# A change to a kernel

A Trainium2 kernel in Tile. Each change is traced through the code before it is run; then its result is given, and at the end why.

## The inputs

From the reference program:

~~~python
D_MODEL = 1024
BATCH = 1
SEQ = 128
DEPTH = 2
DEC_BATCH = 1
DEC_SEQ = 512
PAST_LEN = 128
N_GROUPS = 4
GROUP_W = D_MODEL // N_GROUPS
HEAD_DIM = 64
CONV_CH = GROUP_W
CONV_WIDTH = 3
SGU_W = GROUP_W
SGU_HEADS = SGU_W // HEAD_DIM
CHUNK = 128
MLA_HEADS = 4
MLA_NOPE = 64
MLA_ROPE = 32
MLA_V = GROUP_W // MLA_HEADS
MLA_Q_LORA = D_MODEL // 4
MLA_KV_LORA = D_MODEL // 8
SWA_HEADS = GROUP_W // HEAD_DIM
SWA_KV_HEADS = 2
SWA_GROUP = SWA_HEADS // SWA_KV_HEADS
SWA_WINDOW = 128
SWA_BLOCK = 128
Q_BLOCK = 128
MLP_HIDDEN = 4 * D_MODEL
GRID_W = 64
ROPE_THETA = 10000.0
EPS = 1e-6
N_MOD = 6
IN_COLS = 3 * CONV_CH + 2 * SGU_W + MLA_Q_LORA + MLA_KV_LORA + MLA_ROPE + (SWA_HEADS + 2 * SWA_KV_HEADS) * HEAD_DIM
MLA_SCALE = (MLA_NOPE + MLA_ROPE) ** -0.5
SWA_SCALE = HEAD_DIM ** -0.5
NEG_INF = -1e30
kernel_name = 'hybrid_flow_prefix_step'
~~~

The reference program's inputs, by name, type and shape:

~~~text
x_prompt: float32 [1, 128, 1024]
x_sample: float32 [1, 512, 1024]
cache_mla_ckv: float32 [1, 2, 128, 128]
cache_mla_kpe: float32 [1, 2, 128, 32]
cache_swa_k: float32 [1, 2, 128, 2, 64]
cache_swa_v: float32 [1, 2, 128, 2, 64]
c: float32 [1, 1024]
c_ctx: float32 [1024]
w_ada: float32 [2, 1024, 6144]
b_ada: float32 [2, 6144]
norm1: float32 [2, 1024]
norm2: float32 [2, 1024]
w_in: float32 [2, 1024, 2208]
conv_w: float32 [2, 3, 256]
sgu_norm: float32 [2, 256]
sgu_w: float32 [2, 4, 128, 128]
sgu_b: float32 [2, 4, 128]
mla_q_norm: float32 [2, 256]
mla_w_q_up: float32 [2, 256, 384]
mla_kv_norm: float32 [2, 128]
mla_w_kv_up: float32 [2, 128, 512]
swa_sink: float32 [2, 4]
w_out: float32 [2, 1024, 1024]
mlp_w1: float32 [2, 1024, 4096]
mlp_w2: float32 [2, 4096, 1024]
final_norm: float32 [1024]
~~~

## The kernel

This version passes the check below. Parts that the changes do not touch are left out, as marked.

~~~python
from contextlib import ExitStack
import numpy as np
import concourse.bass as bass
import concourse.tile as tile
from concourse import mybir
from concourse._compat import with_exitstack
from concourse.masks import make_identity
F32 = mybir.dt.float32
F32R = mybir.dt.float32r
BF16 = mybir.dt.bfloat16
AF = mybir.ActivationFunctionType
ALU = mybir.AluOpType
AX = mybir.AxisListType
PSUM = bass.MemoryType.PSUM
D = 1024
KT = 8
LAT = 512
CTX = 128
TOK = LAT + CTX
DEPTH = 2
HID = 4096
EPS = 1e-6
MLA_SCALE = 96 ** -0.5
SWA_SCALE = 0.125
GELU_C = 0.044715
K_FIRST = (0, 1, 2, 3, 6, 7, 4, 5)
NB = 4
C1 = ((1, 1),)
C2 = ((1, 1, 0), (1, 0, 0))
GELU_S = float(np.sqrt(2.0 / np.pi))
HALVES = ((0, 384), (384, 256))
REGIONS = (((0, 384, 0),), ((384, 128, 0), (512, 128, 1)))
U_SQ, U_SK, U_AC, U_AX, U_AB = 0, 2, 3, 5, 7
U_W1 = 9
U_W2 = 41
N_UNITS = 73
V_BADA, V_N1, V_N2, V_QN, V_CW, V_SB, V_END = 0, 48, 56, 64, 66, 72, 76
R_KV, R_SG, R_SINK, R_END = 0, 128, 384, 388
@with_exitstack
def step_kernel(ctx, tc, xT, wf, wt, wt3, wo1, wo2, wq, wkvs, wada, wnat, wnat2, vec, rows, fnorm, cvec, cache, kpec,
                masks, rope_s, rope_q, rope_k, o_y, o_ckv, o_kpe, o_k, o_v):
    nc = tc.nc
    const = ctx.enter_context(tc.tile_pool(name="const", bufs=1))
    lay = ctx.enter_context(tc.tile_pool(name="lay", bufs=1))
    pool_a = ctx.enter_context(tc.tile_pool(name="pa", bufs=12))
    pool_b = ctx.enter_context(tc.tile_pool(name="pb", bufs=6))
    pool_p = ctx.enter_context(tc.tile_pool(name="pp", bufs=5))
    pool_t = ctx.enter_context(tc.tile_pool(name="pt", bufs=3))
    rawp = ctx.enter_context(tc.tile_pool(name="raw", bufs=3))
    hlp = ctx.enter_context(tc.tile_pool(name="hl", bufs=4))
    t2 = ctx.enter_context(tc.tile_pool(name="t2", bufs=3))
    sm = ctx.enter_context(tc.tile_pool(name="sm", bufs=2))
    mm = ctx.enter_context(tc.tile_pool(name="mm", bufs=2, space=PSUM))
    fl = ctx.enter_context(tc.tile_pool(name="fl", bufs=2, space=PSUM))
    s2 = ctx.enter_context(tc.tile_pool(name="s2", bufs=2, space=PSUM))
    uid = [0]
    def nm(s):
        uid[0] += 1
        return f"{s}_{uid[0]}"
    turn = [0]
    def bank(s="bk", which=None):
        if which is None:
            which = turn[0]
            turn[0] ^= 1
        return (mm, fl)[which].tile([128, 512], F32, tag=("mm", "fl")[which], name=nm(s))
    def bank2(s="bk2"):
        return s2.tile([128, 2, 512], F32, tag="s2", name=nm(s))
    def ta(shape, s, dt=F32R):
        return pool_a.tile(shape, dt, tag="a", name=nm(s))
    def tb(shape, s, dt=F32R):
        return pool_b.tile(shape, dt, tag="b", name=nm(s))
    def tp(shape, s):
        return pool_p.tile(shape, F32, tag="p", name=nm(s))
    def tt(shape, s, dt=F32R):
        return pool_t.tile(shape, dt, tag="t", name=nm(s))
    def pair():
        return [ta([128, 2, TOK], "y") for _ in range(2)]
    def tmp2(shape, s):
        return t2.tile(shape, F32, tag="t2", name=nm(s))
    def f(ap):
        return ap.bitcast(F32)
    x = const.tile([128, KT, TOK], F32, name="x")
    cb = const.tile([128, 2, D], F32, name="cb")
    cs = const.tile([128, 2, KT], F32, name="cs")
    nc.sync.dma_start(out=cs, in_=cvec)
    vecs = []
    for l in range(DEPTH):
        vecs.append(const.tile([128, V_END], F32, name=f"vec{l}"))
    nc.sync.dma_start(out=vecs[0], in_=vec[0])
    for k in range(0, KT, 2):
        nc.scalar.dma_start(out=x[:, k:k + 2, :], in_=xT[:, k:k + 2, :])
    ident = const.tile([128, 128], F32, name="ident")
    make_identity(nc, ident)
    ones = const.tile([128, 1], F32, name="ones")
    nc.vector.memset(ones, 1.0)
    mhalf = const.tile([128, 8], F32, name="mhalf")
    nc.gpsimd.memset(mhalf, -0.5)
    fn = const.tile([128, KT], F32, name="fn")
    msk = const.tile([128, 768], BF16, name="msk")
    rq = const.tile([128, TOK], F32, name="rq")
    def late_consts():
        wide = tt([128, 768], "wide", F32)
        nc.sync.dma_start(out=wide, in_=masks)
        nc.vector.tensor_copy(msk, wide)
        nc.sync.dma_start(out=vecs[1], in_=vec[1])
        nc.sync.dma_start(out=rq, in_=rope_q)
        nc.sync.dma_start(out=fn, in_=fnorm)
    ce = const.tile([128, 2, KT], F32, name="ce")
    nc.scalar.activation(ce, cs, AF.Exp, scale=-1.0)
    nc.vector.tensor_scalar_add(ce, ce, 1.0)
    nc.vector.reciprocal(ce, ce)
    nc.vector.tensor_mul(cs, cs, ce)
    def broadcast_c():
        for g in range(2):
            for j in range(2):
                ps = bank("cb")
                for i in range(4):
                    k = 4 * j + i
                    nc.tensor.matmul(ps[:, 128 * i:128 * (i + 1)], lhsT=cs[:, g, k:k + 1].to_broadcast([128, 128]),
                                     rhs=ident, start=True, stop=True)
                nc.scalar.copy(cb[:, g, 512 * j:512 * (j + 1)], ps)
    modt = [const.tile([128, 2, 48], F32, name=f"mod{l}") for l in range(DEPTH)]
    mods = [[modt[l][:, g, :] for g in range(2)] for l in range(DEPTH)]
    gains = [[[const.tile([128, KT], F32, name=f"gain{l}{g}{n}") for n in range(2)] for g in range(2)]
             for l in range(DEPTH)]
    def ada_tile(l, ct, pool=None):
        raw = pool([128, D], "adaw", F32) if pool else rawp.tile([128, D], F32, tag="raw", name=nm("adaw"))
        nc.sync.dma_start(out=raw, in_=wada[l, ct])
        junk = bank2("junk").rearrange("p a b -> p (a b)")
        for g in range(2):
            nc.vector.tensor_tensor_reduce(
                out=raw if g else junk, in0=raw, in1=cb[:, g, :], op0=ALU.mult, op1=ALU.add, scale=1.0,
                scalar=vecs[l][:, V_BADA + ct:V_BADA + ct + 1], accum_out=mods[l][g][:, ct:ct + 1])
        v, k = divmod(ct, KT)
        if v in (1, 4):
            gain(l, v // 4, k, 1)
    def gain(l, n, k, w):
        base, c0 = (V_N1, V_N2)[n], (KT, 4 * KT)[n] + k
        for g in range(2):
            nc.vector.scalar_tensor_tensor(
                out=gains[l][g][n][:, k:k + w], in0=mods[l][g][:, c0:c0 + w], scalar=1.0,
                in1=vecs[l][:, base + k:base + k + w], op0=ALU.add, op1=ALU.mult)
    class AdaRows:
        def __init__(self, k0, nk):
            self.k0, self.nk = k0, nk
            self.ps = bank2("adar") if nk == 4 else bank("adar").rearrange("p (v n) -> p v n", v=2)
        def step(self, k, raw):
            w = 128 * self.nk
            for v in range(2):
                nc.tensor.matmul(self.ps[0:2, v, :], lhsT=cs[:, :, k], rhs=raw[:, w * v:w * v + w],
                                 start=(k == 0 and (v == 0 or self.nk == 4)),
                                 stop=(k == KT - 1 and (v == 1 or self.nk == 4)))
        def finish(self):
            k0, nk = self.k0, self.nk
            r = ta([128, 2, 128 * nk], "adas", F32)
            nc.scalar.copy(r[0:2], self.ps[0:2])
            pt = bank("adat")
            for v in range(2):
                for k in range(nk):
                    c0 = 2 * (nk * v + k)
                    nc.tensor.transpose(pt[:, c0:c0 + 2], r[0:2, v, 128 * k:128 * k + 128], ident[0:2, 0:2])
            for v in range(2):
                c0 = KT * v + k0
                nc.vector.tensor_tensor(
                    out=modt[0][:, :, c0:c0 + nk].rearrange("p g k -> p k g"),
                    in0=pt[:, 2 * nk * v:2 * nk * (v + 1)].rearrange("p (k g) -> p k g", g=2),
                    in1=vecs[0][:, V_BADA + c0:V_BADA + c0 + nk].unsqueeze(2).to_broadcast([128, nk, 2]), op=ALU.add)
            gain(0, 0, k0, nk)
    def ada_stream():
        for v in range(2, 6):
            for k in range(KT):
                yield 0, v * KT + k
        for ct in range(48):
            yield 1, ct
    ada_it = ada_stream()
    def ada_steps(n, pool=None):
        for _ in range(n):
            t = next(ada_it, None)
            if t is not None:
                ada_tile(*t, pool)
    def load_unit(src, n=1024, pool=False):
        raw = rawp.tile([128, 1024], F32, tag="raw", name=nm("raw"))
        nc.sync.dma_start(out=raw[:, :n], in_=src)
        hl = hlp.tile([128, 2, 1024], F32R, tag="hl", name=nm("hl"))
        nc.scalar.copy(hl[:, 0, :n], raw[:, :n])
        (nc.gpsimd if pool else nc.vector).tensor_sub(hl[:, 1, :n], raw[:, :n], f(hl[:, 0, :n]))
        return hl
    def transpose(out, src):
        nc.tensor.transpose(out, src, ident)
    def mm3(out, lhs, rhs, start, stop):
        nc.tensor.matmul(out, lhsT=lhs[0], rhs=rhs[0], start=start, stop=False)
        nc.tensor.matmul(out, lhsT=lhs[0], rhs=rhs[1], start=False, stop=False)
        nc.tensor.matmul(out, lhsT=lhs[1], rhs=rhs[0], start=False, stop=stop)
    def split(h_out, l_out, src):
        nc.scalar.copy(h_out, src)
        nc.vector.tensor_sub(l_out, src, f(h_out))
    class Norm:
        def __init__(self):
            self.rb = None
            self.s = tp([128, TOK], "ss")
        def add(self, k, t0, n, pool=False):
            if k == 0:
                nc.scalar.activation(self.s[:, t0:t0 + n], x[:, k, t0:t0 + n], AF.Square)
                return
            sq = tmp2([128, 384], "sq")
            nc.scalar.activation(sq[:, :n], x[:, k, t0:t0 + n], AF.Square)
            (nc.gpsimd if pool else nc.vector).tensor_add(self.s[:, t0:t0 + n], self.s[:, t0:t0 + n], sq[:, :n])
        def start(self):
            for k in range(KT):
                for t0, n in HALVES:
                    self.add(k, t0, n)
            self.rb = tp([128, TOK], "rbs")
            for half in range(2):
                rb = self.rstd(half)
                t0, n = HALVES[half]
                nc.scalar.copy(self.rb[:, t0:t0 + n], rb[:, :n])
        def rstd(self, half):
            t0, n = HALVES[half]
            nt = n // 128
            two = bank2("rb")
            rb, ps = two[:, 0, :], two[:, 1, :]
            for i in range(nt):
                nc.tensor.matmul(ps[:, i:i + 1], lhsT=self.s[:, t0 + 128 * i:t0 + 128 * (i + 1)],
                                 rhs=ones, start=True, stop=True)
            st = sm.tile([128, 2, 4], F32, tag="nst", name=nm("nst"))
            nc.vector.tensor_scalar(out=st[:, 0, :nt], in0=ps[:, :nt], scalar1=1.0 / D, scalar2=EPS,
                                    op0=ALU.mult, op1=ALU.add)
            nc.gpsimd.tensor_tensor(out=st[:, 1, :nt], in0=st[:, 0, :nt], in1=mhalf[:, :nt], op=ALU.pow)
            for i in range(nt):
                nc.tensor.matmul(rb[:, 128 * i:128 * (i + 1)],
                                 lhsT=st[:, 1, i:i + 1].to_broadcast([128, 128]), rhs=ident,
                                 start=True, stop=True)
            return rb
    def first_modulate():
        h = [ta([128, 2, TOK], "h") for _ in range(KT)]
        ar = AdaRows(0, 4)
        norm = Norm()
        broadcast_c()
        norm.start()
        for k in range(KT):
            raw = (tb if k % 2 == 0 or k >= 6 else tt)([128, D], "adan", F32)
            nc.sync.dma_start(out=raw, in_=wnat[k])
            ar.step(k, raw)
        ts = [None] * KT
        for i in range(3):
            two = ta([128, 2, TOK], "xr", F32)
            ts[2 * i], ts[2 * i + 1] = two[:, 0, :], two[:, 1, :]
        ts[6], ts[7] = tp([128, TOK], "xr"), tp([128, TOK], "xr")
        for k in range(KT):
            nc.vector.tensor_mul(ts[k], x[:, k, :], norm.rb)
        ar.finish()
        for k in (6, 7):
            ada_tile(0, k, tb)
            ada_tile(0, KT + k, tb)
        ar = AdaRows(4, 2)
        for k in range(0, KT, 2):
            raw = tb([128, 2, 512], "adan", F32)
            nc.sync.dma_start(out=raw, in_=wnat2[:, k:k + 2, :])
            for i in range(2):
                ar.step(k + i, raw[:, i, :])
        ar.finish()
        for k in K_FIRST:
            t = ts[k]
            for t0, n, g in ((0, LAT, 0), (LAT, CTX, 1)):
                nc.scalar.activation(t[:, t0:t0 + n], t[:, t0:t0 + n], AF.Identity,
                                     scale=gains[0][g][0][:, k:k + 1], bias=mods[0][g][:, k:k + 1])
            nc.scalar.copy(h[k][:, 0, :], t)
            nc.vector.tensor_sub(h[k][:, 1, :], t, f(h[k][:, 0, :]))
        late_consts()
        return h
    class Modulate:
        def __init__(self, norm, l, which):
            self.norm, self.l, self.which, self.sh = norm, l, which, (0, 24)[which]
            self.h, self.rb = [None] * KT, [None] * 2
        def step(self, half, k):
            if half == 0:
                self.h[k] = ta([128, 2, TOK], "h")
            if k == 0:
                self.rb[half] = self.norm.rstd(half)
            b0 = HALVES[half][0]
            t = tmp2([128, 384], "mt")
            for t0, n, g in REGIONS[half]:
                o = t0 - b0
                nc.vector.scalar_tensor_tensor(
                    out=t[:, o:o + n], in0=x[:, k, t0:t0 + n], scalar=gains[self.l][g][self.which][:, k:k + 1],
                    in1=self.rb[half][:, o:o + n], op0=ALU.mult, op1=ALU.mult)
            for t0, n, g in REGIONS[half]:
                o = t0 - b0
                shift = mods[self.l][g][:, self.sh + k:self.sh + k + 1]
                hh = self.h[k][:, 0, t0:t0 + n]
                nc.scalar.activation(hh, t[:, o:o + n], AF.Identity, bias=shift)
                nc.vector.scalar_tensor_tensor(
                    out=self.h[k][:, 1, t0:t0 + n], in0=t[:, o:o + n], scalar=shift,
                    in1=f(hh), op0=ALU.add, op1=ALU.subtract)
    class Final:
        def __init__(self, norm):
            self.norm, self.rb, self.h = norm, [None] * 2, None
        def step(self, half, k):
            t0, n = HALVES[half]
            if k == 0:
                self.rb[half] = self.norm.rstd(half)
            if k % 2 == 0:
                self.y = ta([128, 2, 384], "yo", F32)
            nc.vector.scalar_tensor_tensor(out=self.y[:, k % 2, :n], in0=x[:, k, t0:t0 + n], scalar=fn[:, k:k + 1],
                                           in1=self.rb[half][:, :n], op0=ALU.mult, op1=ALU.mult)
            if k % 2:
                (nc.sync if k % 4 == 1 else nc.scalar).dma_start(out=o_y[:, k - 1:k + 1, t0:t0 + n],
                                                                 in_=self.y[:, :, :n])
    def act(h, k, t0, n):
        return h[k][:, 0, t0:t0 + n], h[k][:, 1, t0:t0 + n]
    def gate_add(ps, m, half, l, gate, norm):
        b0 = HALVES[half][0]
        for t0, n, g in REGIONS[half]:
            nc.vector.scalar_tensor_tensor(
                out=x[:, m, t0:t0 + n], in0=ps[:, t0 - b0:t0 - b0 + n],
                scalar=mods[l][g][:, gate + m:gate + m + 1], in1=x[:, m, t0:t0 + n],
                op0=ALU.mult, op1=ALU.add)
        if norm is not None:
            norm.add(m, *HALVES[half], m < 6)
    def layer(l, h, next_norm, nxt):
        vl = vecs[l]
        row = lay.tile([128, R_END], F32, tag="row", name=nm("row"))
        nc.sync.dma_start(out=row, in_=rows[l].partition_broadcast(128))
        nsink = lay.tile([128, 4], F32, tag="nsink", name=nm("nsink"))
        nc.vector.tensor_scalar_mul(nsink, row[:, R_SINK:R_SINK + 4], -1.0)
        sink = row[:, R_SINK:R_SINK + 4]
        def tm_block(srcs, kn, cols, evac):
            seq = (0, 1, 3, 2) if l == 0 else (0, 1, 2, 3)
            us = {i: load_unit(srcs[i], kn * cols, l == 0) for i in seq}
            ks = [i * kn + k for i in seq for k in range(kn)]
            if l == 0:
                ada_steps(4, tt)
            for tiles in ((0, 1, 2), (3, 4)):
                if len(tiles) == 3:
                    pss = {t: bank("tm") for t in tiles}
                else:
                    two = bank2("tm")
                    pss = {t: two[:, i, :] for i, t in enumerate(tiles)}
                for i in seq:
                    u = us[i]
                    for t in tiles:
                        for k in range(kn):
                            kk = i * kn + k
                            mm3(pss[t][:, :cols], act(h, kk, 128 * t, 128),
                                (u[:, 0, k * cols:(k + 1) * cols], u[:, 1, k * cols:(k + 1) * cols]),
                                kk == ks[0], kk == ks[-1])
                for t in tiles:
                    evac(t, pss[t])
        st = lay.tile([128, 3, 8], F32, tag="st", name=nm("st"))
        rstd = lay.tile([128, 3, 8], F32, tag="rstd", name=nm("rstd"))
        def tm_rstd(kind, tiles, width, pre=1.0):
            a, b = tiles[0], tiles[-1] + 1
            nc.vector.tensor_scalar(out=st[:, kind, a:b], in0=st[:, kind, a:b], scalar1=pre / width,
                                    scalar2=EPS, op0=ALU.mult, op1=ALU.add)
            nc.gpsimd.tensor_tensor(out=rstd[:, kind, a:b], in0=st[:, kind, a:b], in1=mhalf[:, a:b], op=ALU.pow)
        def sumsq(kind, t, src):
            junk = tmp2([128, 256], "junk")
            nc.scalar.activation(junk[:, :src.shape[-1]], src, AF.Square, accum_out=st[:, kind, t:t + 1])
        cq = tb([128, 5, 256], "cq", F32)
        ckp = tb([128, 1280], "ckp", F32)
        ckv = ckp[:, 0:640].rearrange("p (t d) -> p t d", t=5)
        kp = ckp[:, 640:1280].rearrange("p (t d) -> p t d", t=5)
        def evac_q(t, ps):
            nc.scalar.copy(cq[:, t, :], ps[:, :256])
            sumsq(0, t, ps[:, :256])
            nc.scalar.copy(kp[:, t, 0:32], ps[:, 256:288])
            if t in (2, 4):
                tiles = (0, 1, 2) if t == 2 else (3, 4)
# ... lines 369 to 389 left out
        def gelu2(out, ps):
            a = tmp2([128, 256], "ga")
            nc.scalar.activation(a, ps, AF.Square)
            nc.vector.scalar_tensor_tensor(out=a, in0=a, scalar=1.0 / GELU_C, in1=ps, op0=ALU.add, op1=ALU.mult)
            nc.scalar.activation(a, a, AF.Tanh, scale=GELU_S * GELU_C)
            nc.vector.scalar_tensor_tensor(out=out, in0=a, scalar=1.0, in1=ps, op0=ALU.add, op1=ALU.mult)
# ... lines 396 to 410 left out
        vctx = lay.tile([128, 128], F32, tag="vctx", name=nm("vctx"))
# ... lines 412 to 448 left out
        def next_unit():
            while fillers and len(loaded) < 2:
                src = fillers.pop(0)
                loaded.append(load_unit(src, src.shape[-1]))
            return loaded.pop(0)
# ... lines 454 to 467 left out
        def run(gen):
            for _ in gen:
                pass
# ... lines 471 to 475 left out
        xc = lay.tile([128, 3, 128], F32, tag="xc", name=nm("xc"))
# ... lines 477 to 497 left out
        def sgu_fm():
            for c in range(2):
                for t0, n in HALVES:
                    ps = bank("sgut", 1)
                    for i in range(n // 128):
                        transpose(ps[:, 128 * i:128 * (i + 1)], u_t[:, t0 // 128 + i, 128 * c:128 * (c + 1)])
                    yield
                    nc.scalar.activation(y_sgu[c][:, 0, t0:t0 + n], ps[:, :n], AF.Copy, scale=0.5)
                    nc.vector.scalar_tensor_tensor(
                        out=y_sgu[c][:, 1, t0:t0 + n], in0=ps[:, :n], scalar=0.5,
                        in1=f(y_sgu[c][:, 0, t0:t0 + n]), op0=ALU.mult, op1=ALU.subtract)
        y_conv = pair()
        cbuf = [None] * 4
        def conv_c(c):
            pc = yield from fm_tile()
            t, y = tt([128, TOK], "ct", F32), tp([128, TOK], "cy")
            cbuf[2 * c], cbuf[2 * c + 1] = t, y
            for (t0, n), ps in zip(HALVES, pc):
                nc.scalar.copy(t[:, t0:t0 + n], ps[:, :n])
        def conv_x(c):
            t, y = cbuf[2 * c], cbuf[2 * c + 1]
            px = yield from fm_tile()
            for (t0, n), ps in zip(HALVES, px):
                nc.vector.tensor_mul(t[:, t0:t0 + n], t[:, t0:t0 + n], ps[:, :n])
            w = vl[:, V_CW + 3 * c:V_CW + 3 * c + 3]
            nc.scalar.activation(y, t, AF.Copy, scale=w[:, 1:2])
            for a, b in ((0, LAT), (LAT, TOK)):
                nc.vector.scalar_tensor_tensor(out=y[:, a + 1:b], in0=t[:, a:b - 1], scalar=w[:, 0:1],
                                               in1=y[:, a + 1:b], op0=ALU.mult, op1=ALU.add)
                nc.vector.scalar_tensor_tensor(out=y[:, a:b - 1], in0=t[:, a + 1:b], scalar=w[:, 2:3],
                                               in1=y[:, a:b - 1], op0=ALU.mult, op1=ALU.add)
        def conv_b(c):
            y = cbuf[2 * c + 1]
            pb = yield from fm_tile()
            for (t0, n), ps in zip(HALVES, pb):
                nc.vector.tensor_mul(y[:, t0:t0 + n], y[:, t0:t0 + n], ps[:, :n])
            split(y_conv[c][:, 0, :], y_conv[c][:, 1, :], y)
        y_swa = pair()
        RNG = ((0, 3), (0, 4), (1, 4), (2, 3))
        MSK = (384, 128, 128, 0)
        ORDER = ((0, 1, 2, 3), (2, 3, 4, 1))
        def finish(pv, dst, kt, r0, q0, n):
            yt = tmp2([128, 256], "yt")
            r = slice(r0, r0 + 64)
            nc.scalar.copy(yt[0:64, :n], pv[64:128, :n])
            nc.vector.tensor_add(yt[r, :n], pv[0:64, :n], yt[0:64, :n])
            split(dst[kt][r, 0, q0:q0 + n], dst[kt][r, 1, q0:q0 + n], yt[r, :n])
        PS, PTS = {}, {}
        def swa_front(i):
# ... lines 547 to 549 left out
            S = bank2("S")
            P = PS[i] = [tp([128, 512], "P") for _ in range(2)]
            a = sm.tile([128, 4, 2], F32, tag="as", name=nm("as"))
# ... lines 553 to 572 left out
        def swa_back(i):
            hq, hf = divmod(i, 2)
            n, g = divmod(hq, 2)
            P = PS.pop(i)
            PT = [tt([128, 2, 2, 256], "PT") for _ in range(2)]
# ... lines 578 to 600 left out
        def ctx_softmax(S, P, snk):
            a = sm.tile([128, 4, 4], F32, tag="ac", name=nm("ac"))
# ... lines 603 to 620 left out
        def ctx_transpose(P):
            ps = bank("ptc", 0)
            for i in range(4):
                transpose(ps[:, 128 * i:128 * i + 128], P[:, i, :])
            nc.scalar.copy(P.rearrange("p a b -> p (a b)"), ps)
        def swa_ctx_front():
            S2 = bank2("sc")
            S = [S2[:, i // 2, 128 * (i % 2):128 * (i % 2) + 128] for i in range(4)]
            for hq in range(4):
                n, g = divmod(hq, 2)
                r = slice(64 * n, 64 * n + 64)
                nc.tensor.matmul(S[hq], lhsT=xc[r, g, :], rhs=xc[r, 2, :], start=True, stop=True)
            P = PS["ctx"] = tt([128, 4, 128], "pc", F32)
            ctx_softmax(S, P, True)
            yield
        def swa_ctx_back():
            P = PS.pop("ctx")
            ctx_transpose(P)
            yield
            pv = bank("pvc", 0).rearrange("p (n q) -> p n q", n=4)
            for hq in range(4):
                n, g = divmod(hq, 2)
                nc.tensor.matmul(pv[64 * g:64 * g + 64, n, :], lhsT=vctx[:, 64 * n:64 * n + 64],
                                 rhs=P[:, hq, :], start=True, stop=True)
            for n in range(2):
                split(y_swa[n][:, 0, LAT:], y_swa[n][:, 1, LAT:], pv[:, n, :])
        def out_tile(m, half, parts, nrm):
            t0, n = HALVES[half]
            ps = bank("out", 1)
            for i, (k, u, c0) in enumerate(parts):
                mm3(ps[:, :n], (u[:, 0, c0:c0 + 128], u[:, 1, c0:c0 + 128]), act(ys, k, t0, n),
                    i == 0, i == len(parts) - 1)
            gate_add(ps, m, half, l, 16, nrm)
        def parts1(u):
            return [(k, u, 128 * k) for k in range(6)]
        def out1(m):
            parts = parts1(next_unit())
            out_tile(m, 0, parts, None)
            if m < NB:
                yield
                out_tile(m, 1, parts, None)
            if l == 0 and m < 3:
                ada_steps(1)
# ... lines 664 to 678 left out
        ckx = lay.tile([128, 2, 128], F32R, tag="ckx", name=nm("ckx"))
        kx = lay.tile([128, 4, 128], F32, tag="kx", name=nm("kx"))
        qx = lay.tile([128, 4, 128], F32, tag="qx", name=nm("qx"))
        vm = [ta([128, 5, 2, 2, 64], "vm") for _ in range(2)]
        vmx = lay.tile([128, 256], F32, tag="vmx", name=nm("vmx"))
        kk = [tb([128, 2, TOK], "kk") for _ in range(2)]
        NOPE = (slice(0, 64), slice(64, 128))
        ROPE = (slice(64, 128), slice(0, 64))
# ... lines 687 to 767 left out
        def mla_front(i):
            hd, hf = divmod(i, 2)
            ke, qq = kk[hd % 2], qqs[hd]
            P = PS[i] = [tp([128, TOK], "Pm") for _ in range(2)]
            a = sm.tile([128, 4, 2], F32, tag="as", name=nm("as"))
            for j in range(2):
                c = 2 * hf + j
                S = bank2("S")
# ... lines 776 to 785 left out
        def mla_back(i):
            hd, hf = divmod(i, 2)
            P = PS.pop(i)
            PT = [tt([128, 2, 2, 256], "PTm") for _ in range(3)]
            for b in range(3):
                ps = bank("pt", 0)
                nk = 2 if b < 2 else 1
                for i in range(nk):
                    kt = 2 * b + i
                    for j in range(2):
                        transpose(ps[:, 256 * i + 128 * j:256 * i + 128 * j + 128],
                                  P[j][:, 128 * kt:128 * kt + 128])
                split(PT[b][:, 0, 0:nk].rearrange("p a b -> p (a b)"),
                      PT[b][:, 1, 0:nk].rearrange("p a b -> p (a b)"), ps[:, :256 * nk])
                if b:
                    yield
            pv = bank("pv", 0)
            seq = [(s, kt) for kt in range(4) for s in range(2)] + [(1, 4), (0, 4)]
            for z, (s, kt) in enumerate(seq):
                v = vm[hd // 2][:, kt, hd % 2]
                lhs = v.rearrange("p s d -> p (s d)") if s == 0 else v[:, 0, :]
                nc.tensor.matmul(pv[0:128 if s == 0 else 64, 0:256], lhsT=lhs, rhs=PT[kt // 2][:, s, kt % 2, :],
                                 start=(z == 0), stop=(z == len(seq) - 1))
            finish(pv, y_mla, hd // 2, 64 * (hd % 2), 256 * hf, 256)
        def mla_ctx_front():
            S = bank2("sc")[:, 0, :].rearrange("p (h k) -> p h k", h=4)
            for hd in range(4):
                nc.tensor.matmul(S[:, hd, :], lhsT=qx[:, hd, :], rhs=kx[:, hd, :], start=True, stop=True)
            P = PS["ctx"] = tp([128, 4, 128], "pc")
            ctx_softmax(S, P, False)
            yield
        def mla_ctx_back():
            P = PS.pop("ctx")
            ctx_transpose(P)
            yield
            pv = bank("pvc", 0).rearrange("p (n q) -> p n q", n=4)
            for hd in range(4):
                r0 = 64 * (hd % 2)
                nc.tensor.matmul(pv[r0:r0 + 64, hd // 2, :], lhsT=vmx[:, 64 * hd:64 * hd + 64],
                                 rhs=P[:, hd, :], start=True, stop=True)
            for n in range(2):
                split(y_mla[n][:, 0, LAT:], y_mla[n][:, 1, LAT:], pv[:, n, :])
        qqs = [None] * 4
        def q_pair(pair):
            for i in range(2):
                qqs[2 * pair + i] = (tb if pair == 0 else ta)([128, 2, LAT], "qq")
            yield from mla_q(pair, qqs[2 * pair:2 * pair + 2])
        y_mla = []
        def side():
            yield from qk(1)
            yield
            for c in range(2):
                yield from conv_c(c)
                yield
                yield from conv_x(c)
                yield
                yield from conv_b(c)
                yield
        def pairs(fronts, backs, fill, counts):
            run(fronts[0])
            for i, back in enumerate(backs):
                if i + 1 < len(fronts):
                    run(fronts[i + 1])
                n = counts[i % len(counts)]
                for z in range(len(n)):
                    for _ in range(n[z]):
                        next(fill, None)
                    next(back, None)
                run(back)
        def load_up():
            up["kv"] = load_unit(wkvs[l, :, 0:512], 512)
            up["q"] = load_unit(wq[l])
        run(qk(2))
        run(qk(0))
# ... lines 860 to 865 left out
        for piece in (mla_ckv(), mla_cq(), mla_kpe(), mla_k(0), q_pair(0), mla_v()):
            run(piece)
        y_mla.extend(tb([128, 2, TOK], "ymla") for _ in range(2))
        ys = y_conv + y_sgu + y_swa + y_mla
        def side2():
            for m in range(8):
                yield from out1(m)
                yield
        def second():
            run(mla_k(1))
            run(q_pair(1))
            yield from mla_front(4)
        s_ = side2()
        pairs([mla_front(i) for i in range(4)] + [second(), mla_front(5), mla_ctx_front(), mla_front(6), mla_front(7)],
              [mla_back(i) for i in range(6)] + [mla_ctx_back(), mla_back(6), mla_back(7)], s_, C2)
        run(s_)
        norm2 = Norm()
        mod = Modulate(norm2, l, 1)
        uo = [load_unit(wo2[l, i]) for i in range(2)]
        def parts2(m):
            return [(6 + k, uo[m // 4], 512 * k + 128 * (m % 4)) for k in range(2)]
        def out2(m, half, parts):
            out_tile(m, half, parts, norm2)
        for m in range(8):
            out2(m, 0, parts2(m))
        for m in range(NB):
            out2(m, 1, parts2(m))
        done = 0
        for m in range(NB, 8):
            out2(m, 1, parts1(load_unit(wo1[l, m], 768)) + parts2(m))
            while m > NB and done * (7 - NB) < 6 * (m - NB):
                mod.step(0, done)
                done += 1
        mod.step(0, 6)
        mod.step(0, 7)
        h2 = mod.h
        def mlp1_tile(u, ui, half):
            t0, n = HALVES[half]
            ps = bank("w1")
            for k in range(KT):
                mm3(ps[:, :n], (u[:, 0, 128 * k:128 * (k + 1)], u[:, 1, 128 * k:128 * (k + 1)]),
                    act(h2, k, t0, n), k == 0, k == KT - 1)
            r, q = tp([128, 384], "rr")[:, :n], tp([128, 384], "rq")[:, :n]
            hh = ui[:, 0, t0:t0 + n]
            nc.scalar.activation(r, ps[:, :n], AF.Relu)
            nc.gpsimd.tensor_mul(q, r, r)
            nc.scalar.activation(hh, r, AF.Square)
            nc.vector.tensor_sub(ui[:, 1, t0:t0 + n], q, f(hh))
        def mlp1(j):
            ut = [(ta if j % 2 == 0 else tb)([128, 2, TOK], "u") for _ in range(4)]
            if j == 0:
                us = [load_unit(wf[l, U_W1 + i], pool=True) for i in range(4)]
                for half in range(2):
                    for i in range(4):
                        mlp1_tile(us[i], ut[i], half)
                        if half == 0 and i == 0:
                            for k in range(KT):
                                mod.step(1, k)
            else:
                for i in range(4):
                    u = load_unit(wf[l, U_W1 + 4 * j + i])
                    for half in range(2):
                        mlp1_tile(u, ut[i], half)
                    if l == 0:
                        ada_steps(2 if j == 1 else 1)
            return ut
        def mlp2_tile(ut, u, m, half, nrm):
            t0, n = HALVES[half]
            ps = bank("w2")
            for k in range(4):
                c0 = 256 * k + 128 * (m % 2)
                mm3(ps[:, :n], (u[:, 0, c0:c0 + 128], u[:, 1, c0:c0 + 128]), act(ut, k, t0, n), k == 0, k == 3)
            gate_add(ps, m, half, l, 40, nrm)
        def mlp2(j, ut):
            if j < 7:
                for i in range(4):
                    u = load_unit(wf[l, U_W2 + 4 * j + i])
                    for m in (2 * i, 2 * i + 1):
                        for half in range(2):
                            mlp2_tile(ut, u, m, half, None)
                    if l == 0:
                        ada_steps(1)
            else:
                us = [load_unit(wf[l, U_W2 + 4 * j + i]) for i in range(4)]
                for m in range(8):
                    mlp2_tile(ut, us[m // 2], m, 0, next_norm)
                for m in range(8):
                    mlp2_tile(ut, us[m // 2], m, 1, next_norm)
                    if m >= 2:
                        nxt.step(0, m - 2)
                for half, k in ((0, 6), (0, 7)) + tuple((1, k) for k in range(KT)):
                    nxt.step(half, k)
        prev = mlp1(0)
        for j in range(8):
            cur = prev
            if j < 7:
                prev = mlp1(j + 1)
            mlp2(j, cur)
    h = first_modulate()
    for l in range(DEPTH):
        norm = Norm()
        nxt = Modulate(norm, l + 1, 0) if l + 1 < DEPTH else Final(norm)
        layer(l, h, norm, nxt)
        h = nxt.h
def _rope(dim):
    rows = LAT // 64
    row = np.repeat(np.arange(rows, dtype=np.float32), 64)
    col = np.tile(np.arange(64, dtype=np.float32), rows)
    half = dim // 2
    inv = (np.float32(10000.0) ** (-np.arange(0, half, 2, dtype=np.float32) / np.float32(half))).astype(np.float32)
    ar, ac = row[:, None] * inv[None], col[:, None] * inv[None]
    ang = np.concatenate([ar, ar, ac, ac], axis=-1)
    sign = np.ones(dim, np.float32)
    q = dim // 4
    sign[0:q] = -1
    sign[2 * q:3 * q] = -1
    return np.cos(ang).astype(np.float32), (np.sin(ang) * sign).astype(np.float32)
def _fm(v):
    return np.swapaxes(v.reshape(v.shape[:-1] + (-1, 128)), -1, -2)
def _units(w, kts, cols):
    return w.reshape(kts, 128, cols).transpose(1, 0, 2).reshape(128, kts * cols)
def _pack(inp):
    c = np.ascontiguousarray
    a = {}
    xx = np.concatenate([inp["x_sample"][0], inp["x_prompt"][0]], axis=0)
    a["xT"] = c(xx.T.reshape(KT, 128, TOK).transpose(1, 0, 2))
    w_in = inp["w_in"]
    ab, ac, ax, u, v, cq, ckv, kpe, sq, sk, sv = np.split(
        w_in, np.cumsum([256, 256, 256, 256, 256, 256, 128, 32, 256, 128]), axis=-1)
    wf = np.empty((DEPTH, N_UNITS, 128, 1024), np.float32)
    wt = np.empty((DEPTH, 2, 4, 128, 768), np.float32)
    wt3 = np.empty((DEPTH, 4, 128, 576), np.float32)
# ... lines 998 to 1001 left out
    for l in range(DEPTH):
        s4 = sq[l].reshape(D, 2, 2, 64)
        for g in range(2):
            wf[l, U_SQ + g] = _units(s4[:, :, g, :].reshape(D, 128), KT, 128)
        wf[l, U_SK] = _units(sk[l], KT, 128)
        for i in range(2):
            s = slice(128 * i, 128 * i + 128)
            wf[l, U_AC + i] = _units(ac[l][:, s], KT, 128)
            wf[l, U_AX + i] = _units(ax[l][:, s], KT, 128)
            wf[l, U_AB + i] = _units(ab[l][:, s], KT, 128)
        w = inp["w_out"][l]
        w = np.concatenate([w[0:512], w[768:1024], w[512:768]])
# ... lines 1014 to 1023 left out
        b0 = np.concatenate([u[l], ckv[l]], axis=-1)
# ... lines 1025 to 1041 left out
    wa = inp["w_ada"][0].reshape(KT, 128, 6, D)
# ... lines 1043 to 1056 left out
    a["kpec"] = c(np.tile(inp["cache_mla_kpe"][0].transpose(0, 2, 1), (1, 4, 1)))
# ... lines 1058 to 1060 left out
    prev = np.where(j >= i, 0, big).astype(np.float32)
# ... lines 1062 to 1074 left out
_ORDER = ["xT", "wf", "wt", "wt3", "wo1", "wo2", "wq", "wkvs", "wada", "wnat", "wnat2", "vec", "rows", "fnorm", "cvec", "cache", "kpec",
          "masks", "rope_s", "rope_q", "rope_k"]
_OUTS = [(128, KT, TOK), (DEPTH, 128, 128), (DEPTH, 128, 32), (DEPTH, 128, 128), (DEPTH, 128, 128)]
def kernel(**inputs):
# ... lines 1079 to 1083 left out
    for name in _ORDER:
        arr = packed[name]
        arrays[f"in_{name}"] = arr
        args.append(nc.dram_tensor(f"in_{name}", arr.shape, mybir.dt.from_np(arr.dtype), kind="ExternalInput").ap())
    for i, shape in enumerate(_OUTS):
        args.append(nc.dram_tensor(f"out_{i}", shape, F32, kind="ExternalOutput").ap())
# ... lines 1090 to 1098 left out
~~~

## The check

Each version is built for the chip and then run in the instruction-level simulator with its race detector on. The run must end, and the outputs must be finite and agree with the reference within bounds. A version can fail by a data race, a semaphore race, a deadlock, NaN or inf, wrong values, a read of memory that it has not written, or a refusal by the build. The simulator fills memory that was never written with NaN and refuses most reads of bytes that still belong to an earlier tile. Tile gives a tile its slot at its first write; tiles of one tag take their slots in the order in which the code first writes them, while other ready work may be reordered; a deadlock over slots is found when the kernel is built. The race detector takes semaphore waits and drains, with what follows from them, as order. Queue order serves between TensorE's matmuls and transposes, except in the row-tile case below; on another engine it does not order a compute instruction's write after an earlier compute instruction's read, whatever the distance. It also counts as data races, when nothing orders them, two engines on one PSUM bank and 32-partition quadrant, reads included; two matmuls from different row tiles of one tiling mode into one bank and quadrant; and two Pool instructions in which different Q7 cores both read or both write the same 16 partitions, the cores being counted from each operand's start partition. A wait on an engine's compute instruction covers its earlier compute instructions. Most reads of SBUF or PSUM bytes last written under another tensor's name are refused, padding included.

## Change 1, to the kernel above

~~~diff
--- before.py
+++ after.py
@@ -24,11 +24,13 @@
 SWA_SCALE = 0.125
 GELU_C = 0.044715
 K_FIRST = (0, 1, 2, 3, 6, 7, 4, 5)
+K_PAIRS = (0, 4, 1, 5, 2, 6, 3, 7)
 NB = 4
 C1 = ((1, 1),)
 C2 = ((1, 1, 0), (1, 0, 0))
 GELU_S = float(np.sqrt(2.0 / np.pi))
 HALVES = ((0, 384), (384, 256))
+HT = TOK // 2
 REGIONS = (((0, 384, 0),), ((384, 128, 0), (512, 128, 1)))
 U_SQ, U_SK, U_AC, U_AX, U_AB = 0, 2, 3, 5, 7
 U_W1 = 9
@@ -41,11 +43,9 @@
                 masks, rope_s, rope_q, rope_k, o_y, o_ckv, o_kpe, o_k, o_v):
     nc = tc.nc
     const = ctx.enter_context(tc.tile_pool(name="const", bufs=1))
-    lay = ctx.enter_context(tc.tile_pool(name="lay", bufs=1))
     pool_a = ctx.enter_context(tc.tile_pool(name="pa", bufs=12))
     pool_b = ctx.enter_context(tc.tile_pool(name="pb", bufs=6))
     pool_p = ctx.enter_context(tc.tile_pool(name="pp", bufs=5))
-    pool_t = ctx.enter_context(tc.tile_pool(name="pt", bufs=3))
     rawp = ctx.enter_context(tc.tile_pool(name="raw", bufs=3))
     hlp = ctx.enter_context(tc.tile_pool(name="hl", bufs=4))
     t2 = ctx.enter_context(tc.tile_pool(name="t2", bufs=3))
@@ -53,6 +53,14 @@
     mm = ctx.enter_context(tc.tile_pool(name="mm", bufs=2, space=PSUM))
     fl = ctx.enter_context(tc.tile_pool(name="fl", bufs=2, space=PSUM))
     s2 = ctx.enter_context(tc.tile_pool(name="s2", bufs=2, space=PSUM))
+    phase = {}
+    def open_phase(name, **pools):
+        phase["stack"] = ExitStack()
+        for key, bufs in pools.items():
+            phase[key] = phase["stack"].enter_context(
+                tc.tile_pool(name=f"{key}_{name}", bufs=bufs, reuse_waits="tile"))
+    def close_phase():
+        phase.pop("stack").close()
     uid = [0]
     def nm(s):
         uid[0] += 1
@@ -72,7 +80,7 @@
     def tp(shape, s):
         return pool_p.tile(shape, F32, tag="p", name=nm(s))
     def tt(shape, s, dt=F32R):
-        return pool_t.tile(shape, dt, tag="t", name=nm(s))
+        return phase["pt"].tile(shape, dt, tag="t", name=nm(s))
     def pair():
         return [ta([128, 2, TOK], "y") for _ in range(2)]
     def tmp2(shape, s):
@@ -96,14 +104,8 @@
     mhalf = const.tile([128, 8], F32, name="mhalf")
     nc.gpsimd.memset(mhalf, -0.5)
     fn = const.tile([128, KT], F32, name="fn")
-    msk = const.tile([128, 768], BF16, name="msk")
-    rq = const.tile([128, TOK], F32, name="rq")
     def late_consts():
-        wide = tt([128, 768], "wide", F32)
-        nc.sync.dma_start(out=wide, in_=masks)
-        nc.vector.tensor_copy(msk, wide)
         nc.sync.dma_start(out=vecs[1], in_=vec[1])
-        nc.sync.dma_start(out=rq, in_=rope_q)
         nc.sync.dma_start(out=fn, in_=fnorm)
     ce = const.tile([128, 2, KT], F32, name="ce")
     nc.scalar.activation(ce, cs, AF.Exp, scale=-1.0)
@@ -126,7 +128,10 @@
     def ada_tile(l, ct, pool=None):
         raw = pool([128, D], "adaw", F32) if pool else rawp.tile([128, D], F32, tag="raw", name=nm("adaw"))
         nc.sync.dma_start(out=raw, in_=wada[l, ct])
-        junk = bank2("junk").rearrange("p a b -> p (a b)")
+        if "me" in phase:
+            junk = phase["me"].tile([128, D], BF16, tag="junk", bufs=1, name=nm("junk"))
+        else:
+            junk = bank2("junk").rearrange("p a b -> p (a b)")
         for g in range(2):
             nc.vector.tensor_tensor_reduce(
                 out=raw if g else junk, in0=raw, in1=cb[:, g, :], op0=ALU.mult, op1=ALU.add, scale=1.0,
@@ -187,10 +192,10 @@
         return hl
     def transpose(out, src):
         nc.tensor.transpose(out, src, ident)
-    def mm3(out, lhs, rhs, start, stop):
-        nc.tensor.matmul(out, lhsT=lhs[0], rhs=rhs[0], start=start, stop=False)
-        nc.tensor.matmul(out, lhsT=lhs[0], rhs=rhs[1], start=False, stop=False)
-        nc.tensor.matmul(out, lhsT=lhs[1], rhs=rhs[0], start=False, stop=stop)
+    def mm3(out, lhs, rhs, start, stop, more=False):
+        nc.tensor.matmul(out, lhsT=lhs[0], rhs=rhs[0], start=start, stop=False, skip_group_check=more)
+        nc.tensor.matmul(out, lhsT=lhs[0], rhs=rhs[1], start=False, stop=False, skip_group_check=more)
+        nc.tensor.matmul(out, lhsT=lhs[1], rhs=rhs[0], start=False, stop=stop, skip_group_check=more)
     def split(h_out, l_out, src):
         nc.scalar.copy(h_out, src)
         nc.vector.tensor_sub(l_out, src, f(h_out))
@@ -306,6 +311,50 @@
             if k % 2:
                 (nc.sync if k % 4 == 1 else nc.scalar).dma_start(out=o_y[:, k - 1:k + 1, t0:t0 + n],
                                                                  in_=self.y[:, :, :n])
+    class Blocks:
+        def __init__(self, norm, l):
+            self.norm, self.l, self.rb = norm, l, [None] * 2
+            self.hf = [None] * 4
+            self.op = {}
+        def make(self, op):
+            get = tb if op == "b22" else ta
+            two = [get([128, 2, 2, HT], "h" + op) for _ in range(2)]
+            self.op[op] = [two[s // 2][:, s % 2] for s in range(4)]
+        def put(self, op, s, src, pool=False):
+            o = self.op[op][s]
+            nc.scalar.copy(o[:, 0, :], src)
+            (nc.gpsimd if pool else nc.vector).tensor_sub(o[:, 1, :], src, f(o[:, 0, :]))
+        def step(self, half, k):
+            if k == 0:
+                self.rb[half] = self.norm.rstd(half)
+                for op in (("b11", "b21") if half == 0 else ("t2", "t3", "t1", "t4", "b22")):
+                    self.make(op)
+            z, s = divmod(k, 4)
+            if half == 0 and z == 0:
+                self.hf[s] = tb([128, 2, TOK], "hf", F32)
+            hf = self.hf[s]
+            b0 = HALVES[half][0]
+            for t0, n, g in REGIONS[half]:
+                nc.vector.scalar_tensor_tensor(
+                    out=hf[:, z, t0:t0 + n], in0=x[:, k, t0:t0 + n], scalar=gains[self.l][g][1][:, k:k + 1],
+                    in1=self.rb[half][:, t0 - b0:t0 - b0 + n], op0=ALU.mult, op1=ALU.mult)
+            for t0, n, g in REGIONS[half]:
+                nc.scalar.activation(hf[:, z, t0:t0 + n], hf[:, z, t0:t0 + n], AF.Identity,
+                                     bias=mods[self.l][g][:, 24 + k:25 + k])
+            if half == 0:
+                self.put(("b11", "b21")[z], s, hf[:, z, :HT])
+            elif z == 1:
+                b11, b12, b21, b22 = hf[:, 0, :HT], hf[:, 0, HT:], hf[:, 1, :HT], hf[:, 1, HT:]
+                t3, t2_ = tmp2([128, HT], "t3"), tmp2([128, HT], "t2")
+                nc.gpsimd.tensor_sub(t3, b12, b22)
+                nc.vector.tensor_sub(b12, b11, b12)
+                nc.vector.tensor_add(t2_, b22, b12)
+                self.put("t2", s, t2_)
+                self.put("t3", s, t3, True)
+                self.put("t1", s, b12)
+                nc.gpsimd.tensor_sub(b21, b21, t2_)
+                self.put("t4", s, b21, True)
+                self.put("b22", s, b22)
     def act(h, k, t0, n):
         return h[k][:, 0, t0:t0 + n], h[k][:, 1, t0:t0 + n]
     def gate_add(ps, m, half, l, gate, norm):
@@ -319,6 +368,13 @@
             norm.add(m, *HALVES[half], m < 6)
     def layer(l, h, next_norm, nxt):
         vl = vecs[l]
+        lay = phase["lay"]
+        wide = tt([128, 768], "wide", F32)
+        nc.sync.dma_start(out=wide, in_=masks)
+        msk = lay.tile([128, 768], BF16, tag="msk", name=nm("msk"))
+        nc.vector.tensor_copy(msk, wide)
+        rq = lay.tile([128, TOK], F32, tag="rq", name=nm("rq"))
+        nc.sync.dma_start(out=rq, in_=rope_q)
         row = lay.tile([128, R_END], F32, tag="row", name=nm("row"))
         nc.sync.dma_start(out=row, in_=rows[l].partition_broadcast(128))
         nsink = lay.tile([128, 4], F32, tag="nsink", name=nm("nsink"))
@@ -880,7 +936,7 @@
               [mla_back(i) for i in range(6)] + [mla_ctx_back(), mla_back(6), mla_back(7)], s_, C2)
         run(s_)
         norm2 = Norm()
-        mod = Modulate(norm2, l, 1)
+        mod = Blocks(norm2, l)
         uo = [load_unit(wo2[l, i]) for i in range(2)]
         def parts2(m):
             return [(6 + k, uo[m // 4], 512 * k + 128 * (m % 4)) for k in range(2)]
@@ -894,41 +950,99 @@
         for m in range(NB, 8):
             out2(m, 1, parts1(load_unit(wo1[l, m], 768)) + parts2(m))
             while m > NB and done * (7 - NB) < 6 * (m - NB):
-                mod.step(0, done)
+                mod.step(0, K_PAIRS[done])
                 done += 1
-        mod.step(0, 6)
-        mod.step(0, 7)
-        h2 = mod.h
-        def mlp1_tile(u, ui, half):
-            t0, n = HALVES[half]
-            ps = bank("w1")
-            for k in range(KT):
-                mm3(ps[:, :n], (u[:, 0, 128 * k:128 * (k + 1)], u[:, 1, 128 * k:128 * (k + 1)]),
-                    act(h2, k, t0, n), k == 0, k == KT - 1)
-            r, q = tp([128, 384], "rr")[:, :n], tp([128, 384], "rq")[:, :n]
-            hh = ui[:, 0, t0:t0 + n]
-            nc.scalar.activation(r, ps[:, :n], AF.Relu)
-            nc.gpsimd.tensor_mul(q, r, r)
-            nc.scalar.activation(hh, r, AF.Square)
-            nc.vector.tensor_sub(ui[:, 1, t0:t0 + n], q, f(hh))
-        def mlp1(j):
-            ut = [(ta if j % 2 == 0 else tb)([128, 2, TOK], "u") for _ in range(4)]
-            if j == 0:
-                us = [load_unit(wf[l, U_W1 + i], pool=True) for i in range(4)]
-                for half in range(2):
-                    for i in range(4):
-                        mlp1_tile(us[i], ut[i], half)
-                        if half == 0 and i == 0:
-                            for k in range(KT):
-                                mod.step(1, k)
-            else:
-                for i in range(4):
-                    u = load_unit(wf[l, U_W1 + 4 * j + i])
-                    for half in range(2):
-                        mlp1_tile(u, ut[i], half)
-                    if l == 0:
-                        ada_steps(2 if j == 1 else 1)
-            return ut
+        mod.step(0, K_PAIRS[6])
+        mod.step(0, K_PAIRS[7])
+        close_phase()
+        open_phase(f"mlp{l}", me=1)
+        me = phase["me"]
+        class Pair:
+            def __init__(self, p):
+                self.p = p
+                pool = (lambda: me.tile([128, 2, TOK], F32R, tag="u", bufs=2, name=nm("u"))) if p % 3 == 0 \
+                    else (lambda: tb([128, 2, TOK], "u"))
+                self.u = [pool(), pool()]
+                self.r, self.q = [None] * 2, [None] * 2
+            def load(self):
+                self.raw = []
+                for i in range(2):
+                    raw = rawp.tile([128, 2, 512], F32, tag="raw", name=nm("raw"))
+                    nc.sync.dma_start(out=raw, in_=wf[l, U_W1 + 2 * self.p + i].rearrange("p (a b) -> p a b", a=2))
+                    self.raw.append(raw)
+            def hl(self, src, n=2, pool=False):
+                t = hlp.tile([128, 2, 2, 512], F32R, tag="hl", name=nm("hl"))
+                nc.scalar.copy(t[:, 0, :n], src)
+                (nc.gpsimd if pool else nc.vector).tensor_sub(t[:, 1, :n], src, f(t[:, 0, :n]))
+                return t
+            def w1(self):
+                self.wa = self.hl(self.raw[0])
+            def w2(self):
+                r1, r2 = self.raw
+                s23 = me.tile([128, 2, 512], F32, tag="s", bufs=3, name=nm("s"))
+                s14 = me.tile([128, 2, 512], F32, tag="s", bufs=3, name=nm("s"))
+                nc.gpsimd.tensor_add(s14[:, 0], r2[:, 0], r2[:, 1])
+                nc.gpsimd.tensor_add(s23[:, 0], r1[:, 0], s14[:, 0])
+                nc.gpsimd.tensor_add(s23[:, 1], r1[:, 0], r2[:, 0])
+                nc.gpsimd.tensor_add(s14[:, 1], r1[:, 1], s23[:, 0])
+                self.ws23 = self.hl(s23)
+                self.ws14 = self.hl(s14)
+                self.w22 = self.hl(r2[:, 1:2], 1, True)
+            def mul(self, ps, w, i, op, start):
+                for s in range(4):
+                    c = slice(128 * s, 128 * s + 128)
+                    b = mod.op[op][s]
+                    mm3(ps, (w[:, 0, i, c], w[:, 1, i, c]), (b[:, 0, :], b[:, 1, :]), start and s == 0, s == 3,
+                        not start)
+            def first(self):
+                self.a = bank("qa")[:, :HT]
+                self.mul(self.a, self.wa, 0, "b11", True)
+                self.q1 = me.tile([128, HT], F32, tag="q1", bufs=1, name=nm("q1")) \
+                    if self.p != 1 else tmp2([128, HT], "q1")
+                nc.scalar.copy(self.q1, self.a)
+            def second(self):
+                self.mul(self.a, self.wa, 1, "b21", False)
+                self.r[0] = tp([128, TOK], "rr")
+                nc.scalar.activation(self.r[0][:, :HT], self.a, AF.Relu)
+            def square(self, i):
+                r, u = self.r[i], self.u[i]
+                q = tp([128, TOK], "rq")
+                nc.gpsimd.tensor_mul(q, r, r)
+                nc.scalar.activation(u[:, 0, :], r, AF.Square)
+                nc.vector.tensor_sub(u[:, 1, :], q, f(u[:, 0, :]))
+            def rest(self, second):
+                bv = bank("qb")[:, :HT]
+                cd = bank2("qcd")
+                c, d = cd[:, 0, :HT], cd[:, 1, :HT]
+                self.mul(bv, self.ws23, 0, "t2", True)
+                v, w = tmp2([128, HT], "V"), tmp2([128, HT], "W")
+                nc.vector.tensor_sub(v, bv, self.q1)
+                self.mul(c, self.ws23, 1, "t3", True)
+                nc.vector.tensor_add(w, c, v)
+                if second:
+                    self.second()
+                self.mul(d, self.ws14, 0, "t1", True)
+                r0, r1 = self.r[0], tp([128, TOK], "rr")
+                self.r[1] = r1
+                nc.vector.tensor_sub(r1[:, HT:], w, d)
+                self.mul(c, self.w22, 0, "t4", False)
+                nc.vector.tensor_add(r1[:, :HT], c, v)
+                nc.scalar.activation(r1, r1, AF.Relu)
+                self.square(1)
+                self.mul(d, self.ws14, 1, "b22", False)
+                nc.vector.tensor_sub(r0[:, HT:], d, v)
+                nc.scalar.activation(r0[:, HT:], r0[:, HT:], AF.Relu)
+                self.square(0)
+        def full(p):
+            x_ = Pair(p)
+            x_.load()
+            x_.w1()
+            x_.w2()
+            x_.first()
+            x_.rest(True)
+            if l == 0:
+                ada_steps(2)
+            return x_.u
         def mlp2_tile(ut, u, m, half, nrm):
             t0, n = HALVES[half]
             ps = bank("w2")
@@ -955,14 +1069,33 @@
                         nxt.step(0, m - 2)
                 for half, k in ((0, 6), (0, 7)) + tuple((1, k) for k in range(KT)):
                     nxt.step(half, k)
-        prev = mlp1(0)
+        us = []
+        head = [Pair(p) for p in range(2)]
+        for x_ in head:
+            x_.load()
+            x_.w1()
+            x_.first()
+            x_.second()
+            x_.w2()
+            if x_.p == 0:
+                for k in K_PAIRS:
+                    mod.step(1, k)
+        for x_ in head:
+            x_.rest(False)
+            us += x_.u
         for j in range(8):
-            cur = prev
             if j < 7:
-                prev = mlp1(j + 1)
-            mlp2(j, cur)
+                us += full(2 * j + 2)
+            mlp2(j, us[4 * j:4 * j + 4])
+            if j < 7:
+                us += full(2 * j + 3)
+        close_phase()
+        del phase["me"]
+    open_phase("mix0", lay=1, pt=3)
     h = first_modulate()
     for l in range(DEPTH):
+        if l:
+            open_phase(f"mix{l}", lay=1, pt=3)
         norm = Norm()
         nxt = Modulate(norm, l + 1, 0) if l + 1 < DEPTH else Final(norm)
         layer(l, h, norm, nxt)
~~~

### Trace

1. The diff, hunk by hunk.
 - Constants: `K_PAIRS`, and `HT` = 320.
 - Pools `lay` and `pt` become phase pools. `open_phase`/`close_phase` open and close them, and `tt` uses `phase["pt"]`.
 - `msk` and `rq` move from `const` into `lay`, loaded once per layer.
 - `ada_tile`: `junk` becomes a BF16 SBUF tile while `me` exists.
 - `mm3` gains `skip_group_check`.
 - `Blocks` replaces `Modulate` before the MLP: operand tiles of tags a and b, shapes [128,2,2,320].
 - `Pair` and `full` replace `mlp1`: tags raw, hl, s, q1, u, b, p, t2, both bank tags and s2.
 - The main loop gets a head of two pairs, then `full` around `mlp2`. The number and place of the `ada_steps` calls change with it.

2. Phase pools. `open_phase("mix0", ...)` precedes `first_modulate`, the first user of `tt`. The first `close_phase()` follows `mod.step(0, K_PAIRS[7])`; after it no printed line uses `row`, `vctx`, `kx`, `msk`, `rq` or `tt`. Space: `me` holds u 10240 + s 12288 + q1 1280 + junk 2048 = 25856 bytes. The mix phase holds pt 12288 plus lay: row 1552, msk 1536, rq 2560, nsink 16, st and rstd 192, vctx 512, xc 1536, ckx 1024, kx 2048, qx 2048, vmx 1024 = 14048. That is 26336, already above `me`. The mix phase itself only moved bytes out of `const`, so the peak does not grow.

3. `msk` and `rq`. Each layer writes them through `wide` and a DMA, before the nested functions read them by closure. Closed.

4. `Blocks` indices. `divmod(k, 4)` gives z = K half and s = subtile. `K_PAIRS` visits (0,4), (1,5), (2,6), (3,7), so `hf[s]` is created at z = 0 of half 0. Half 0 writes tokens 0..383, and `put` reads 0..319. At half 1, z = 1, all 640 tokens of both z are present. t3 = B12-B22; b12 becomes t1 = B11-B12; t2 = B22+t1; t4 = B21-t2. Tile orders the in-place write after the Pool read of `b12`.

5. Are the signs right? S1 = A21+A22, s23[0] = A11+S1, s23[1] = A11+A21, s14[1] = A12+s23[0].
 - v = (A11+A21+A22)(B11-B12+B22) - A11·B11, and w = v + (A11+A21)(B12-B22).
 - w - S1(B11-B12): the B12 terms sum to -(A11+A21+A22)+(A11+A21)+S1 = A21, the B22 terms to A22, and B11 to 0. That is C22.
 - c + v = w + A22(B21-t2): B11 gets (A21+A22)-A22 = A21, B21 gets A22, B12 gets 0, B22 gets 0. That is C21.
 - d - v: B11 gets S1+A11-(A11+S1) = 0; B12 gets -S1+(A11+S1) = A11; B22 gets s14[1]-s23[0] = A12. That is C12.
 The algebra closes.

6. PSUM. `a`, `bv`, `c` and `d` each lie in a bank of their own, and nothing else issues `start=True` there while they are live. The Trainium skill's page "PSUM — Partial Sum Buffer" says a matmul without the first flag adds where the bit is set, and that a synchronised read mid-group is allowed. `first` then `second` on `a`, and t3 then t4 on `c`, fit this. The added vector operations have at most one PSUM operand each, and the added Pool operations have none.

7. Tag hl, 4 slots. Head: wa0, ws23_0, ws14_0, w22_0, then wa1 (after `second` of pair 0), then ws23_1 in wa1's slot. ws14_1 has to wait for `rest` of pair 0, which is written later. Is this a cycle? That `rest` needs banks, s2, t2, p and u tiles, and no new hl tile. On t2 it has q1_1, V0, W0 = 3 of 3. On p it has r0_0, r0_1, r1_0 and two q = 5 of 5, as `norm2.s` is finished after `rstd(1)`. It is ready work and can be scheduled ahead. No cycle.

8. Tags a, b and u. Tag a: b11 and b21 take 4, t1 to t4 take 8, 12 of 12 once `ys` is done. Tag b: hf 4 + b22 2 = 6, then b22 2 plus two pairs. Pair 4 follows `mlp2(0)`, which frees pair 1; pair 8 comes with 7 live; pair 14 with 13 live. Tag u, 2 slots: pair 3 after `mlp2(0)`, pair 6 after `mlp2(1)`, pair 9 after `mlp2(3)`, pair 12 after `mlp2(4)`, pair 15 after `mlp2(6)`. Closed. `us[4*j:4*j+4]` is pairs 2j and 2j+1 each time.

9. The modulation stream. `ada_stream` for layer 0 yields entry e = 8(v-2)+k for v = 2..5, then 48 entries for layer 1. `gate_add(ps, m, half, l, 40, nrm)` reads column 40+m, which is v = 5, entry 24+m. Who writes it before the read? Call N the entries done before the MLP. `Blocks.step` needs v = 3 and v = 4, up to entry 23, so N is at least 24.
 Before the change: `mlp1(1)` ran `ada_steps(2)` four times before `mlp2(0)`, so N+8 ≥ 32 entries and all eight gates were written.
 After the change: only `full(2)` with `ada_steps(2)` precedes `mlp2(0)`, and the head has no call.

10. `mlp2(0)` by hand with N = 24. `full(2)` writes entries 24 and 25, columns 40 and 41. i = 0: m = 0 and 1 read columns 40 and 41; then `ada_steps(1)` writes 42. i = 1: m = 2 reads 42; m = 3 reads column 43, entry 27, not yet issued. i = 2 has 44 entries' worth at most up to column 43 while m = 4 and 5 read 44 and 45. In general i needs N+2+i ≥ 26+2i, so i = 3 asks for N ≥ 27.

11. What is N? Correction to the wording in step 10: at i = 2 the written columns end at 43. Printed calls: `tm_block` gives 4 each; the two `wt` matrices and `wt3` suggest three calls, 12; `out1` adds 3 for m < 3. That makes 15, so at least 9 lie in left-out lines. `fm_tile` is left out; the units U_SQ to U_AB number nine, and one step for each would give exactly 24. The old `2 if j == 1` gives exactly 32 before `mlp2(0)`, and the new total 24+28+28 = 80 is exactly the stream's length. All fit N = 24, though the hidden calls are not shown.

12. Consequence. `modt[0]` is a `const` tile, and columns 43 on have no earlier writer. Tile makes a read wait for earlier writers only, not for one written later in the code. So the gate scalar that `gate_add` reads is never-written memory (NaN fill).

13. `junk` as BF16: the sum goes to the F32 `accum_out`, and the BF16 elements are never read. The Trainium skill does not say more.

14. Weighing. Algebra, slots, PSUM groups and space close. The open fault is the first MLP output pass of layer 0, which reads gate columns before the stream writes them. It is certain if N is 24 to 26 and absent from 27 up; the visible counts point to 24. The forecast is a read of never-written modulation gates at m = 3 of `mlp2(0)`.

Verdict before the run: it reads memory that it has not written, or goes out of bounds (chance of passing: 36 in 100).

### Result

The version read memory that it had not written, or went out of bounds.

~~~text
RuntimeError: Attempt to read data for sbuf tensor mod0_114 (id: 16) accessed memory that's uninitialized
~~~

## Trying a fix

Steps 9 and 10 found it: `mod0_114` is `modt[0]`, whose gate columns 40 to 47 `mlp2(0)` reads after only two entries. `Blocks` already needs 24 earlier entries, so eight in `full(2)` supply every gate before the first reader; later readers in the stream then gain slack.

~~~diff
--- before.py
+++ after.py
@@ -1042,5 +1042,5 @@
             x_.rest(True)
             if l == 0:
-                ada_steps(2)
+                ada_steps(8 if p == 2 else 2)
             return x_.u
         def mlp2_tile(ut, u, m, half, nrm):
~~~

With at least 24 entries earlier, eight more complete columns 40 to 47 before `mlp2(0)`. The total becomes at least 86 for 80 entries, and `next(ada_it, None)` makes the surplus harmless. Six more tiles use `raw` and `junk` early, but each is released by its own two reductions, so a slot cycle is unlikely. No tile is added. What remains is a race or a value fault later in the run, hidden by the first stop. A pass is likely. Chance of passing: 82 in 100.

The patched version passed the check.

The run confirms that issuing eight entries in `full(2)` removes the uninitialised read and that the slots suffice; it does not fix how many entries precede the MLP, and the patched version was not run on a chip. The patch cures the fault: all eight gates are written before `mlp2(0)`. It keeps the whole change but bunches six extra tiles there. The head loop might carry some of them.

## Why change 1 failed

The deciding rule comes from the code and the message: a write issued later in the code cannot feed an earlier read. Before the change, four calls of `ada_steps(2)` in `mlp1(1)` protected these lines.

Block i of `mlp2(0)` fails if fewer than 24+i entries precede the MLP. The message names the tensor, not the column, so column 43 at m = 3 is likely only.

A chip would be harmed too: the code scales the MLP output by whatever bytes lie in those columns and adds it to `x` (not run).

The trace in hindsight. The forecast was right, by the real cause. Steps 9 and 10 decided it, with the count N+2+i against 26+2i. One slip is step 10's "44 entries' worth" at i = 2: with N = 24 it is 28 entries, up to column 43, as step 11 corrects. Recounted: 25856 and 26336 bytes, 14 `full` calls for 28 entries plus 28 from `mlp2`, and 80 in the stream all hold. Step 11 rested on left-out lines: "suggest three calls, 12" and one step for each of nine units are guesses. The result settles that N is at most 26; it does not show that N is exactly 24. Steps 5 and 6, on the algebra and PSUM groups, are not settled by the failing run, though the patched version keeps those lines and passed.

To carry over. When a rewrite moves or drops calls that advance a shared generator of computed parameters, count the entries issued before each consumer, at every trip of the consumer's loop, and compare with the old count, not only with the stream's total.
